# A change to a kernel

A Trainium2 kernel in raw Bass. Each change is traced through the code before it is run; then its result is given, and at the end why.

## The inputs

From the reference program:

~~~python
D_MODEL = 1024
BATCH = 1
SEQ = 512
DEPTH = 1
DEC_BATCH = 8
DEC_SEQ = 1
PAST_LEN = 4096
PAGE_SIZE = 128
DH = 64
HA = 8
KVA = 2
GA = HA // KVA
IDX_H = 4
IDX_D = 64
IDX_TOPK = 256
HB = 8
KVB = 2
GB = HB // KVB
CMP_LEN = 32
CMP_STRIDE = 16
CMP_HID = 64
SLC_LEN = 64
SLC_N = 16
WINDOW = 512
MEM_TOK = 256
HM = 4
DHM = 128
N_BUCKETS = 32
MAX_DIST = 128
N_KEYS = 128
N_EXPERTS = N_KEYS * N_KEYS
PEER_HEADS = 8
PEER_DK = 128
PEER_TOPK = 16
MIX_W = 512
N_BRANCH = 3
Q_BLOCK = 128
SLC_Q_BLOCK = 32
PEER_BLOCK = 128
EPS = 1e-6
IN_SPLITS = (('q_a', HA * DH), ('kv_a', KVA * 2 * DH), ('q_idx', IDX_H * IDX_D), ('w_idx', IDX_H), ('k_idx', IDX_D), ('q_b', HB * DH), ('kv_cmp', KVB * 2 * DH), ('kv_slc', KVB * 2 * DH), ('kv_win', KVB * 2 * DH), ('g_nsa', HB * 3), ('q_m', HM * DHM))
IN_W = sum(n for _, n in IN_SPLITS)
kernel_name = 'hybrid_dsa_nsa_mem_peer_step'
~~~

The reference program's inputs, by name, type and shape:

~~~text
x_prompt: float32 [1, 512, 1024]
x_sample: float32 [8, 1, 1024]
mem_prompt: float32 [1, 256, 1024]
cache_a_kv: float32 [320, 128, 2, 2, 64]
cache_a_kidx: float32 [320, 128, 64]
cache_cmp_kv: float32 [320, 128, 2, 2, 64]
cache_slc_kv: float32 [320, 128, 2, 2, 64]
cache_win_kv: float32 [8, 512, 2, 2, 64]
cache_mem_kv: float32 [8, 256, 4, 2, 128]
page_table: int32 [8, 32]
ln_mix: float32 [1024]
w_in: float32 [1024, 2908]
g_qa: float32 [64]
g_ka: float32 [64]
g_qb: float32 [64]
g_kcmp: float32 [64]
g_kslc: float32 [64]
g_kwin: float32 [64]
g_qm: float32 [128]
g_km: float32 [128]
rel_table: float32 [32, 16]
w_cmp1: float32 [2, 32, 64, 64]
w_cmp2: float32 [2, 64, 64]
cmp_pe: float32 [2, 32, 64]
ln_mem: float32 [1024]
w_mem_kv: float32 [1024, 1024]
w_gate: float32 [1024, 3072]
w_branch: float32 [3, 512, 1024]
w_out: float32 [1024, 1024]
ln_ffn: float32 [1024]
w_pq: float32 [1024, 1024]
sub_keys: float32 [2, 128, 64]
u_tab: float32 [16384, 1024]
v_tab: float32 [16384, 1024]
~~~

## The kernel

This version passes the check below. Parts that the changes do not touch are left out, as marked.

~~~python
import math
from contextlib import ExitStack, contextmanager
import numpy as np
import concourse.bass as bass
from concourse import mybir
F32 = mybir.dt.float32
U32 = mybir.dt.uint32
I32 = mybir.dt.int32
ALU = mybir.AluOpType
ACT = mybir.ActivationFunctionType
AX = mybir.AxisListType.X
P = 128
D = 1024
KD = D // P
NPOOL = 320
SEQ, DB, PAST, PAGE = 512, 8, 4096, 128
NPAGE = PAST // PAGE
TP = SEQ // P
NT = TP + 1
ROWS = [P] * TP + [DB]
NCOL = SEQ + DB
DH, HQ, KV, GRP = 64, 8, 2, 4
IH, TOPA_P, TOPA_S = 4, 128, 256
STRIDE, HID = 16, 64
NCH_S, NCH_P = PAST // STRIDE, SEQ // STRIDE
NCMP_S, NCMP_P = NCH_S - 1, NCH_P - 1
OCT = 8
BLK, NBLK, NSEL = 64, PAST // 64, 16
WIN, MEM, HM, DHM = 512, 256, 4, 128
NB = 32
HP, NKEY, PTOP = 8, 128, 16
# ... lines 32 to 34 left out
Q_A, KV_A, Q_I, W_I, K_I = 0, 512, 768, 1024, 1028
Q_B, KV_C, KV_S, KV_W, G_N, Q_M, IN_W = 1092, 1604, 1860, 2116, 2372, 2396, 2908
# ... lines 37 to 40 left out
    half = NB // 2
# ... lines 42 to 46 left out
class Chain:
    def __init__(self, eng, sem):
        self.eng, self.sem, self.n = eng, sem, 0
# ... lines 50 to 53 left out
    def need(self, count):
        self.eng.wait_ge(self.sem, count)
    def link(self, ins):
# ... lines 57 to 66 stand in the diff
def adds_on_vector(n):
    step, m = n + LAG, n % (HP * PTOP)
    if m < SETTLE + 2:
        return n >= HP * PTOP
    if m == SETTLE + 2:
        return False
    retrieving = RETRIEVE_HALF + RETRIEVE_NEXT + MERGE + 2 * TURN + 2 * LINEAR + NORM
# ... lines 74 to 80 stand in the diff
    return by_dve, dve_upto, [n + 1 - dve_upto[n] for n in range(len(by_dve))]
ENGINES = ("tensor", "vector", "scalar", "gpsimd", "sync")
class Stage:
# ... lines 84 to 90 left out
            def _(eng):
                for _ in f(eng) or ():
                    pass
# ... lines 94 to 103 left out
class Beside:
    def __init__(self, ended):
        self.ended, self.stages, self.before = ended, {name: [] for name in ENGINES}, 0
        self.now = {name: None for name in ENGINES}
        self.next_step = 0
        self.to_clear, self.live = [], []
    def stage(self, first, last, give_back, counted=True):
        return SideStage(self, first, last, give_back, counted)
    def reuse(self, sems):
# ... lines 113 to 137 left out
        self.beside, self.first, self.last, self.taken = beside, first, last, 0
# ... lines 139 to 155 left out
        self.clears, self.beside.to_clear = self.beside.to_clear, []
        return self
    def __exit__(self, *error):
        clears, work = self.clears, self.sync_program
# ... lines 160 to 167 left out
class Kernel:
    def __init__(self, nc, ins, outs, scratch):
        self.nc, self.i, self.o, self.s = nc, ins, outs, scratch
        self.beside = None
        self.ctx = ExitStack()
        self.live = []
    def sem(self, name):
        live = self.live if self.beside is None else self.beside.live
        live.append(self.nc.alloc_semaphore(name=name))
        return live[-1]
    def gather_sem(self, name):
        self.live.append(self.nc.alloc_semaphore(name=name))
        return self.live[-1]
# ... lines 181 to 183 left out
    def block(self, steps=1, apart=False):
# ... lines 185 to 194 left out
        steps = list(range(end)) + [10 ** 9]
# ... lines 196 to 199 left out
            def _(sp):
                for s in steps:
                    for lane in lanes:
                        lane.advance("sync", sp, s)
            @block.gpsimd
            def _(pool):
                for s in steps:
                    for lane in lanes:
                        lane.advance("gpsimd", pool, s)
            @block.tensor
            def _(pe):
                for s in steps:
                    for lane in lanes:
                        lane.advance("tensor", pe, s)
            @block.scalar
            def _(act):
                for s in steps:
                    for lane in lanes:
                        lane.advance("scalar", act, s)
            @block.vector
            def _(dve):
                for s in steps:
                    for lane in lanes:
                        lane.advance("vector", dve, s)
# ... lines 224 to 233 left out
    def sb(self, name, shape, dt=F32, ctx=None):
        return (ctx or self.ctx).enter_context(self.nc.sbuf_tensor(name, shape, dt))
    def ps(self, name, shape, ctx, dt=F32):
# ... lines 237 to 247 left out
            def _(pool):
                pool.memset(ident[:], 0.0).then_inc(zero_done, 1)
                pool.memset(self.eps[:], EPS)
                pool.wait_ge(zero_done, 1)
                pool.affine_select(out=ident[:], in_=ident[:], compare_op=ALU.not_equal, fill=1.0, base=0,
                                   pattern=[[-1, P]], channel_multiplier=1).then_inc(ident_done, 1)
# ... lines 254 to 258 left out
            def _(sp):
                for n, name in enumerate(("g_qa", "g_ka", "g_qb", "g_kcmp", "g_kslc", "g_kwin")):
                    sp.dma_start(g64[:, n, :], i[name].partition_broadcast(P)).then_inc(gains_in, 16)
                for n, name in enumerate(("g_qm", "g_km")):
                    sp.dma_start(g128[:, n, :], i[name].partition_broadcast(P)).then_inc(gains_in, 16)
            @block.vector
            def _(dve):
                yield 1.0
                dve.wait_ge(gains_in, 8 * 16)
                dve.tensor_scalar_mul(g64[:, 0, :], g64[:, 0, :], -DH ** -0.5).then_inc(scaled, 1)
                dve.tensor_scalar_mul(g64[:, 2, :], g64[:, 2, :], -DH ** -0.5).then_inc(scaled, 1)
    def norm_rows(self, tag, load, gain, rows, out_t, keep=None, space=None, steps=NORM):
        nc, ident = self.nc, self.ident
        nt = len(rows)
        ctx = ExitStack()
# ... lines 274 to 291 left out
                def _(sp):
                    if from_dram:
                        for t, r in enumerate(rows):
                            sp.dma_start(x[:r, t, :], load[t]).then_inc(x_in[t], 16)
                    sp.dma_start(gb[:], gain.partition_broadcast(P)).then_inc(g_in, 16)
# ... lines 297 to 344 left out
    def linear(self, tag, xt, rows, weights, width, out, add=None, also=(), loaded=None, space=None, step=512, steps=LINEAR, ahead=()):
        nc = self.nc
        nt = len(rows)
        chunks = [(c, min(step, width - c)) for c in range(0, width, step)]
        ctx = ExitStack()
# ... lines 350 to 395 left out
                def _(act):
                    if add is None:
                        yield from evacuate(act, 0, lambda e, o, p, t, c0, n: e.copy(o, p), even_out)
# ... lines 399 to 409 left out
    def norm_heads(self, tag, x, rows, groups, space=None, steps=1, after=None):
        nc = self.nc
        heads = sum(g[1] for g in groups)
        ctx = ExitStack()
# ... lines 414 to 449 left out
                def _(act):
                    yield 0.45
                    act.wait_ge(sums_done, 1)
                    act.activation(ss[:], ss[:], ACT.Sqrt).then_inc(root_done, 1)
    def transposes(self, tag, batches, steps=TURN, waits=(), store=None):
        nc, ident = self.nc, self.ident
        ctx = ExitStack()
# ... lines 457 to 486 left out
                def _(act):
                    for u in range(0, len(batches), 2):
                        yield min(1.0, 0.8 * (u + 1.2) / n_batch)
                        act.wait_ge(tr_done, u + 1)
                        act.copy(batches[u][0], bank(u)).then_inc(act_out, 1)
                @block.vector
                def _(dve):
                    for u in range(1, len(batches), 2):
                        yield min(1.0, 0.8 * (u + 1.2) / n_batch)
                        dve.wait_ge(tr_done, u + 1)
                        dve.tensor_copy(batches[u][0], bank(u)).then_inc(dve_out, 1)
    def copies(self, tag, pairs, done=None, steps=1):
# ... lines 499 to 501 left out
            def _(sp):
                with self.nc.allow_non_contiguous_dma(reason="small rows"):
                    for dst, src in pairs:
                        sp.dma_start(dst, src).then_inc(done, 16)
                sp.wait_ge(done, 16 * len(pairs))
# ... lines 507 to 534 left out
        self.vals = self.sb("values", [P, NT, 3, KV, DH], F32, ctx)
        self.w_idx = self.sb("index_weights", [P, NT, IH], F32, ctx)
        self.g_nsa = self.sb("branch_gates", [P, NT, 3 * HQ], F32, ctx)
        self.new_score = self.sb("new_key_score", [DB, 1], F32, ctx)
# ... lines 539 to 548 left out
        work = ExitStack()
# ... lines 550 to 552 left out
        tmp = ExitStack()
# ... lines 554 to 566 left out
        tables, rows, first = self.lanes = lane["tables"], lane["rows"], lane["first"]
# ... lines 568 to 571 left out
        words, late = (x.rearrange("p a b -> p (a b)") for x in (self.ht[:], self.o_rest))
# ... lines 573 to 585 left out
        self.beside = tables
        tables.next_step = 10
# ... lines 588 to 590 left out
        tables.next_step = 13
# ... lines 592 to 597 left out
        self.beside = first
        first.next_step = 45
        self.compress_prompt(turned, hidden)
        self.compressed = first.before
        self.beside = rows
        with self.nc.psum_tensor("bank_pad_2", [P, 4, 512], F32):
            self.store_and_turn()
        self.beside = None
# ... lines 606 to 611 left out
        pairs = []
# ... lines 613 to 630 left out
        words = self.vals[:].rearrange("p a b c d -> p (a b c d)")
        sq, first, sums = words[:, :512], 512, []
        for _, _, groups in chunks:
# ... lines 634 to 636 left out
        ctx = ExitStack()
# ... lines 638 to 657 left out
                def _(sp):
                    load(sp, 0)
# ... lines 660 to 662 left out
                def _(sp):
                    for j in range(1, nj):
                        if j >= 2:
                            yield (j - 1) / nj
                            sp.wait_ge(mm_done, (j - 1) * NT)
                        load(sp, j)
# ... lines 669 to 750 left out
        ctx = ExitStack()
# ... lines 752 to 767 left out
                def _(pool):
                    pool.wait_ge(self.lanes[2].ended, self.compressed)
                    for t, r in enumerate(ROWS):
                        for n, c0 in enumerate((KV_A, KV_S, KV_W)):
                            src = pr[:r, t, c0:c0 + 256].rearrange("p (g s) -> p g s", g=KV)[:, :, DH:]
                            pool.tensor_copy(vals[:r, t, n], src).then_inc(kept, 1)
                        pool.tensor_copy(w_idx[:r, t, :], pr[:r, t, W_I:W_I + IH]).then_inc(kept, 1)
                @block.scalar
                def _(act):
                    for t, r in enumerate(ROWS):
                        act.activation(g_nsa[:r, t, :], pr[:r, t, G_N:G_N + 3 * HQ], ACT.Sigmoid).then_inc(gated, 1)
# ... lines 779 to 793 left out
        words = self.ht[:].rearrange("p a b -> p (a b)")
# ... lines 795 to 812 left out
        nt = PAST // P + 1
        width, NBANK = nt * P, 4
        words = self.ht[:].rearrange("p a b -> p (a b)")
# ... lines 816 to 826 left out
        ctx = ExitStack()
# ... lines 828 to 830 left out
                self.sem(f"bias_{n}") for n in ("loaded", "iota", "hot", "rep", "mm", "out", "chain", "stored", "row_even", "row_odd"))
# ... lines 832 to 850 left out
                def _(pool):
                    pool.wait_ge(self.mixed_in, 2 * NT)
                    pool.iota(dist_i, pattern=[[-1, width]], base=PAST, channel_multiplier=0).then_inc(iota_done, 1)
# ... lines 854 to 953 left out
            def _(pool):
                for n in range(2):
                    pool.memset(w1[n], 0.0).then_inc(zeroed, 1)
                pool.memset(w2[:], 0.0).then_inc(zeroed, 1)
# ... lines 958 to 973 left out
            def _(pe):
                pe.wait_ge(self.cmp_weights_in, 8 * 16)
                for k in range(2 * STRIDE):
                    if k % 4 == 0:
                        yield 0.9 * k / (2 * STRIDE)
                    last = pe.matmul(pp[:, 0:1], w1[k // STRIDE][:, k % STRIDE, :], pe_t[:, k:k + 1], start=(k == 0), stop=(k == 2 * STRIDE - 1))
                last.then_inc(peh_mm, 1)
            @block.vector
            def _(dve):
                yield 1.0
                dve.wait_ge(peh_mm, 1)
                dve.tensor_copy(peh[:], pp[:, 0:1]).then_inc(peh_done, 1)
# ... lines 986 to 990 left out
        words = self.vals[:].rearrange("p a b c d -> p (a b c d)")
# ... lines 992 to 1039 left out
            def _(act):
                yield 0.58
                act.wait_ge(hid_mm, 1)
                act.activation(hid[:, :, :n], hp, ACT.Gelu_apprx_tanh, bias=peh[:, 0:1]).then_inc(hid_done, 1)
                yield 0.8
                act.wait_ge(sq_sum, 1)
                act.activation(ss[:n], ss[:n], ACT.Sqrt).then_inc(root_done, 1)
# ... lines 1047 to 1080 left out
            def _(dve):
                dve.memset(w2[:], 0.0).then_inc(zeroed, 1)
# ... lines 1083 to 1094 left out
    def compress_samples(self, tmp, wts, weights, part):
# ... lines 1096 to 1099 left out
        NBUF, HALF = 3, NCH_S // 2
# ... lines 1101 to 1276 left out
        ctx = ExitStack()
# ... lines 1278 to 1282 left out
    def bias_of(self, head, first, count, step=1):
        last = SEQ - 1 - first
# ... lines 1285 to 1287 left out
        ctx = ExitStack()
# ... lines 1289 to 1297 left out
                def _(sp):
                    for n in (2, 3, 0, 1):
                        sp.dma_start(self.bias_t[:, 4 * n:4 * n + 4, :], bass.AP(self.s["bias_back"].tensor, 1 + 640 * 4 * n, [[1, P], [640, 4], [1, SEQ]])).then_inc(bias_in, 16)
# ... lines 1301 to 1310 left out
                def _(act):
                    for u, (t, h) in enumerate(units):
                        nk = P * (t + 1)
                        act.wait_ge(mm, u + 1)
                        if u >= 2:
                            act.wait_ge(add_done, u - 1)
                        act.activation(pos[:, u % 2, :nk], sp_[:, u % 2, :nk], ACT.Relu).then_inc(relu_done, 1)
                @block.gpsimd
                def _(pool):
                    for t in range(1, TP):
                        pool.wait_ge(add_done, IH * t)
                        diag = work[:, t - 1, P * t:P * t + P]
                        pool.affine_select(out=diag, in_=diag, compare_op=ALU.is_ge, fill=NEG, base=0,
                                           pattern=[[-1, P]], channel_multiplier=1).then_inc(causal_done, 1)
# ... lines 1325 to 1357 left out
    def attend_prompt(self):
        nc, ht, ident = self.nc, self.ht, self.ident
        ctx = ExitStack()
# ... lines 1361 to 1373 left out
        with ctx:
# ... lines 1375 to 1387 left out
            N = n // 2
# ... lines 1389 to 1561 left out
    def sample_attention(self):
        words = self.side_space()
# ... lines 1564 to 1567 left out
        with picked:
# ... lines 1569 to 1571 left out
            tmp = ExitStack()
            with tmp:
                weights = self.sample_compress_weights(tmp, wts)
                self.index_scores()
                self.recycle()
                indexed = main.before
                self.aside.next_step = main.next_step
                self.compress_samples(tmp, wts, weights, part)
# ... lines 1580 to 1586 stand in the diff
            self.recycle()
            self.sample_selected(phys, past_ix, is_new, placed)
            self.recycle()
# ... lines 1590 to 1597 left out
    def fill_constants(self):
        nc, i = self.nc, self.i
        own, group, heads = self.own_mask, self.group_of, self.heads_of
        words = self.ht[:].rearrange("p a b -> p (a b)")
# ... lines 1602 to 1607 left out
        loaded, made, chain = self.sem("sc_loaded"), self.sem("sc_made"), self.sem("sc_chain")
        with self.block(3) as block:
            @block.sync
            def _(sp):
                sp.dma_start(pages_i, bass.AP(i["page_table"].tensor, 0, [[0, P], [1, DB * NPAGE]])).then_inc(loaded, 16)
                with nc.allow_non_contiguous_dma(reason="the table of pages"):
                    for q in range(16):
                        src = bass.AP(i["page_table"].tensor, q, [[0, 8], [16, 2 * DB]])
                        sp.dma_start(page_of[8 * q:8 * q + 8, :], src).then_inc(loaded, 16)
# ... lines 1617 to 1666 left out
    def attend_samples(self, tag, nk, q0, qz, keys, values, acc, turned=True, waits=(), bias_t=None, bias=None, own=None, own_bias=0,
# ... lines 1668 to 1670 left out
        BH = DB * HQ
        tiles = [(j, min(P, nk - P * j)) for j in range(-(-nk // P))]
        nt = len(tiles)
        nown = DB if own is not None else 0
        units = [(b, j, m) for b in range(DB) for j, m in tiles]
        tmp = ExitStack()
# ... lines 1677 to 1851 left out
    def sample_selected(self, phys, past_ix, is_new, placed):
        outer, ctx = ExitStack(), ExitStack()
        with outer:
# ... lines 1855 to 1860 left out
            with ctx:
                sl_bias_in, windowed = self.sample_dsa(ctx, sl_rows, sl_bias, sl_bias_rows, qz, nsa, bank, phys, past_ix, is_new, placed)
            self.recycle()
            self.sample_slc(sl_rows, sl_bias, sl_bias_in, qz, nsa, windowed)
    def sample_dsa(self, ctx, sl_rows, sl_bias, sl_bias_rows, qz, nsa, bank, phys, past_ix, is_new, placed):
            nc, i, s = self.nc, self.i, self.s
            kv = self.sb("da_kv", [P, 2, DB, KV * 2 * DH], F32, ctx)
# ... lines 1868 to 1874 left out
            queries = self.spread_queries(qz, qa, placed)
            compared = []
            windowed = self.sample_window(ctx, qz, nsa, queries, compressed, compared)
            self.sample_memory(bank, queries)
            rows_at = self.beside.next_step
            landed = self.gather("da_rows", [(kv[:, n // DB, n % DB, :], i["cache_a_kv"].rearrange("n p w -> (n p) w"), phys[:, n:n + 1]) for n in range(2 * DB)]
                                 + [(bias[:, n // DB, n % DB, :], s["bias_pos"], past_ix[:, n:n + 1]) for n in range(2 * DB)], apart=True, steps=DSA_ROWS,
                                 behind=placed)
            self.attend_samples("cm_at", NCMP_S, HQ, qz, keys=lambda b: self.kc_t[:, b, :NCMP_S],
                                values=lambda b, j: self.vc[:min(P, NCMP_S - P * j), b, j].rearrange("p g d -> p (g d)"), acc=nsa, turned=False,
# ... lines 1885 to 1891 stand in the diff
            ones = self.sb("da_ones", [P, DB * HQ], F32, ctx)
            hits = self.sb("da_hits", [DB * HQ, 2 * DB], F32, ctx)
            hit = self.sb("da_hit", [DB * HQ, DB], F32, ctx)
            with nc.psum_tensor("da_h_ps", [P, 512], F32) as h_ps, self.block() as block:
                @block.vector
                def _(dve):
# ... lines 1898 to 1900 left out
                    for sem, count in landed:
                        dve.wait_ge(sem, count)
                    flat = bias[:].rearrange("p j b h -> p (j b) h")[:, :, :HQ]
                    m = is_new[:].unsqueeze(2).to_broadcast([P, 2 * DB, HQ])
# ... lines 1905 to 1911 left out
                def _(pe):
                    pe.wait_ge(was_new, 1)
                    pe.matmul(h_ps[:DB * HQ, :2 * DB], ones[:], is_new[:], start=True, stop=True).then_inc(new_self, 1)
            self.attend_samples("da_at", TOPA_S, 0, qa, keys=lambda b, j: kv[:, j, b, :KV * DH],
                                values=lambda b, j: kv[:, j, b, KV * DH:], acc=out_a,
# ... lines 1917 to 1924 stand in the diff
            def _(pool):
                if behind:
                    pool.wait_ge(*behind)
# ... lines 1928 to 1934 stand in the diff
        return landed
    def index_scores(self):
        nc, i, s, ident = self.nc, self.i, self.s, self.ident
        ctx = ExitStack()
        NU, NBUF = 2 * DB, 4
        with ctx:
# ... lines 1941 to 1948 left out
            ch_in = [self.gather_sem(f"is_ch_in{n}") for n in range(NBUF)]
            w_in, q_done, turned, act_out, dve_out, scored, sum_done, chain, stored = (self.sem(f"is_{n}") for n in (
                "w_in", "q", "turned", "act_out", "dve_out", "scored", "sum", "chain", "stored"))
            with self.block(INDEX) as block:
                @block.sync
                def _(sp):
                    sp.dma_start(w[:].rearrange("p b h -> p (b h)"), bass.AP(s["w8"].tensor, 0, [[0, P], [1, DB * IH]])).then_inc(w_in, 16)
                    sp.wait_ge(sum_done, NU)
                    sp.dma_start(s["score"].rearrange("b (h c t) -> c (b h) t", h=2, t=STRIDE), sc[:]).then_inc(stored, 16)
                    sp.wait_ge(stored, 16)
# ... lines 1959 to 2030 left out
    def select_keys(self, ctx, ready):
        nc, s = self.nc, self.s
        banks = ExitStack()
        NC, NSEG = 2 * DB, P // DB
        W = PAST // NSEG
        LOWEST = -3e38
        with banks:
# ... lines 2038 to 2059 left out
            le = self.sb("sk_le", [P, 2, DB, NSEG], F32, ctx)
# ... lines 2061 to 2068 left out
            (work_in, padded, chain, iota_done, merged, moved_in, cand_ready, cand_out, bar_ready, bar_out, bar_in, counted, summed,
             spread_done, off_done) = (self.sem(f"sk_{n}") for n in (
                 "work_in", "padded", "chain", "iota", "merged", "moved", "cand", "cand_out", "bar", "bar_out", "bar_in", "counted",
# ... lines 2072 to 2100 stand in the diff
                        pool.wait_ge(sem, value)
                    pool.iota(grid_i[:], pattern=[[1, P]], base=1024, channel_multiplier=-1).then_inc(iota_done, 1)
                    pool.iota(col_i[:], pattern=[[P, 2], [0, DB]], base=0, channel_multiplier=1).then_inc(iota_done, 1)
                    pool.iota(seg_i[:], pattern=[[0, 1]], base=0, channel_multiplier=1).then_inc(iota_done, 1)
                @block.tensor
                def _(pe):
                    yield 0.88
                    pe.wait_ge(counted, 1)
                    pe.matmul(sum_ps[:, 0:1], same[:], count[:, 0:1], start=True, stop=True)
                    pe.matmul(sum_ps[:, 1:2], before[:], count[:, 1:2], start=True, stop=True).then_inc(summed, 1)
# ... lines 2111 to 2114 left out
                def _(dve):
                    c = Chain(dve, chain)
                    for sem, value in ready:
                        dve.wait_ge(sem, value)
                    dve.memset(work[:, W:W + 1], LOWEST).then_inc(padded, 1)
                    dve.memset(ones[:], 1.0).then_inc(padded, 1)
# ... lines 2121 to 2197 left out
    def place_keys(self, chosen, phys, past_ix, is_new):
        picked, t_f, t_i, page, hot = chosen
        chain2 = self.sem("sk_chain2")
        with self.block(3) as block:
            @block.vector
            def _(dve):
                c = Chain(dve, chain2)
                for sem, count in picked:
                    dve.wait_ge(sem, count)
# ... lines 2207 to 2213 left out
                for j in range(2):
                    cols = slice(DB * j, DB * j + DB)
                    c.link(dve.tensor_tensor(hot[:], page[:, 0, cols].unsqueeze(2).to_broadcast(full),
                                             self.iota32[:].unsqueeze(1).to_broadcast(full), ALU.is_equal))
# ... lines 2218 to 2221 left out
    def sample_slc(self, rows, bias, bias_in, qz, nsa, windowed):
        i = self.i
        ctx = ExitStack()
        NG = DB * KV
# ... lines 2226 to 2235 stand in the diff
                def _(dve):
# ... lines 2237 to 2243 stand in the diff
        return self.kc_t[:].rearrange("p b n -> p (b n)"), self.vc[:].rearrange("p b j g d -> p (b j g d)")
    def pick_blocks(self, prob, rows, bias_rows):
        BH, NG = DB * HQ, DB * KV
        ctx = ExitStack()
        with ctx:
            pad = self.sb("pb_pad", [BH, NCH_S + 1], F32, ctx)
            imp = self.sb("pb_imp", [BH, 2, NBLK], F32, ctx)
            work = self.sb("pb_work", [NG, NBLK], F32, ctx)
            best = self.sb("pb_best", [NG, 2, 8], F32, ctx)
            blk = self.sb("pb_blk", [NG, NSEL], U32, ctx)
            parts = self.sb("pb_parts", [NG, 2, NSEL], U32, ctx)
            pf = self.sb("pb_pf", [NG, 2, NSEL], F32, ctx)
            blkf = self.sb("pb_blkf", [NG, NSEL], F32, ctx)
# ... lines 2257 to 2268 left out
            with self.block(8) as block:
                @block.sync
                def _(sp):
                    sp.dma_start(pages_i[:], bass.AP(self.i["page_table"].tensor, 0, [[NPAGE, DB], [0, KV], [1, NPAGE]])).then_inc(pages_in, 16)
# ... lines 2273 to 2329 left out
    def side_space(self):
        return self.xT[:].rearrange("p a b -> p (a b)")
# ... lines 2332 to 2337 left out
        self.beside = self.aside
        self.aside.next_step = lane.next_step
# ... lines 2340 to 2342 left out
            def _(pool):
                pool.wait_ge(*compressed)
                pool.dma_start(key_rows, i["win_keys"]).then_inc(rows_in, 16)
                pool.dma_start(value_rows, i["win_values"]).then_inc(rows_in, 16)
# ... lines 2347 to 2349 left out
        self.beside = lane
# ... lines 2351 to 2353 left out
        mt, BH, RING, W = MEM // P, DB * HM, 4, HM * MEM
        ring = self.side_space()[:, :RING * W].rearrange("p (r w) -> p r w", w=W)
        words = self.vals[:].rearrange("p a b c d -> p (a b c d)")
        qz = words[:, :BH * BH].rearrange("p (a b) -> p a b", b=BH)
# ... lines 2358 to 2363 left out
        self.beside = self.aside
# ... lines 2365 to 2407 left out
            def _(act):
                yield 0.52
                act.wait_ge(soft_in, 1)
                act.activation(pr, l_ps, ACT.Exp, bias=mx, scale=DHM ** -0.5, accum_out=sm).then_inc(exp_done, 1)
# ... lines 2412 to 2431 left out
        self.beside = lane
    def finish_rows(self, tag, x_t, o_t, rows, load_x, h, xf, save=None, last=False, early=False, late=False):
        nt, i = len(rows), self.i
        t_view = o_t[:, :KD]
# ... lines 2436 to 2442 stand in the diff
                weights = (wg, wb)
                out_w = (wg, [self.sem(f"{tag}_out_in{b}") for b in range(2)])
                pq_w = ([wb[:].rearrange("p a k n -> p (a k) n"), wg[0]], [self.sem(f"{tag}_pq_in{b}") for b in range(2)])
                def half(name, b):
                    return i[name][:, 512 * b:512 * b + 512].rearrange("(k p) n -> p k n", p=P)
                after = [(4, wg[0], half("w_out", 0), out_w[1][0]), (5, wg[1], half("w_out", 1), out_w[1][1]), (5, pq_w[0][0], half("w_pq", 0), pq_w[1][0])]
                then = [(nt, wg[0], half("w_pq", 1), pq_w[1][1])]
            mixed = self.sb(f"{tag}_mixed", [P, nt, D], F32, tmp)
            turn_steps, linear_steps, norm_steps = (LAST_TURN, LAST_LINEAR, LAST_NORM) if last else (TURN, LINEAR, NORM)
            def turn(name, dst, store=None):
                self.transposes(f"{tag}_{name}", [(dst[:, 4 * q:4 * q + 4, P * t:P * t + r], [mixed[:r, t, P * k:P * k + P] for k in range(4 * q, 4 * q + 4)])
# ... lines 2454 to 2460 stand in the diff
            if late:
                h, h_in = self.sb(f"{tag}_h", [P, nt, D], F32, tmp)[:], self.sem(f"{tag}_h_in")
# ... lines 2463 to 2465 left out
                    sp.wait_ge(h_in, 16 * nt)
            turn("mixed", t_view, load_h)
# ... lines 2468 to 2474 stand in the diff
        o, n = (self.o_first, t) if t < FIRST_TILES else (self.o_rest, t - FIRST_TILES)
        return o[:, :, P * n:P * n + P]
    def finish_prompt(self, tag, t0, t1, h, o_t, late=False):
        self.finish_rows(tag, self.xT[:, :, P * t0:P * t1], o_t, ROWS[t0:t1], self.xs[t0:t1], h, self.xf_prompt[:, t0:t1],
                         save=self.s["h"][P * t0:P * t1].rearrange("(t p) d -> p t d", p=P), early=t0 == 0, late=late)
    def heads_space(self, first, shape):
        words = self.ht[:].rearrange("p a b -> p (a b)")
        return words[:, first:first + shape[0] * shape[1]].rearrange("p (a b) -> p a b", b=shape[1])
    def prompt_experts(self):
        ctx = ExitStack()
        with ctx:
# ... lines 2486 to 2494 left out
            keys = self.sb("pk_sk_t", [P, NKEY], F32, ctx)
# ... lines 2496 to 2533 left out
        xf = self.sb("xf", [P, 1, D], F32, ctx)
# ... lines 2535 to 2537 left out
    def merge(self, tag, xT, oT, rows, mixed, also, weights=None, after=(), samples=False):
        nc, i = self.nc, self.i
        nt, depth = len(rows), 2
        ctx = ExitStack()
        jobs = [(q, c) for q in range(2) for c in range(3)]
        units = [(j, t) for j in range(len(jobs)) for t in range(nt)]
        with ctx:
# ... lines 2545 to 2559 left out
            with self.block(MERGE) as block:
# ... lines 2561 to 2585 left out
                def _(pe):
                    for u, (j, t) in enumerate(units):
# ... lines 2588 to 2612 left out
                        last.then_inc(branch_mm, 1)
# ... lines 2614 to 2627 left out
                def _(dve):
                    ch = Chain(dve, chain)
                    for u, (j, t) in enumerate(units):
                        q, c = jobs[j]
                        r = rows[t]
                        m = mixed[:r, t, 512 * q:512 * q + 512]
                        yield min(1.0, 0.1 + 0.8 * (u + 1.3) / U)
                        dve.wait_ge(sig_done, u + 1)
                        dve.wait_ge(branch_mm, u + 1)
                        if c == 0:
                            dve.tensor_tensor(m, sig[:r, u % 2, :], u_ps[:r, u % 2, :], ALU.mult).then_inc(sum_done, 1)
                        else:
                            if u:
# ... lines 2641 to 2653 stand in the diff
            gate_in, branch_mm, chain, also_done = (self.sem(f"{tag}_mg_{n}") for n in ("gate_in", "branch_mm", "chain", "also"))
            remembered = self.aside.ended, self.aside.before
            with self.block(LAST_MERGE) as block:
                @block.sync
                def _(sp):
                    for j, (q, c) in enumerate(jobs):
                        sp.dma_start(wb[:, j], i["w_branch"][c, :, 512 * q:512 * q + 512].rearrange("(k p) n -> p k n", p=P)).then_inc(w_in[j], 16)
                    for dst, src in also:
# ... lines 2662 to 2667 stand in the diff
                    for j, (q, c) in enumerate(jobs):
                        yield 0.3 + 0.5 * j / J
                        if j == 0:
                            pe.wait_ge(*remembered)
                        pe.wait_ge(w_in[j], 16)
                        for k in range(4):
                            last = pe.matmul(u_ps[:, j, :], oT[:, 4 * c + k, :], wb[:, j, k, :], start=(k == 0), stop=(k == 3))
                        last.then_inc(branch_mm, 1)
                @block.vector
                def _(dve):
                    ch = Chain(dve, chain)
                    for j, (q, c) in enumerate(jobs):
                        m = mixed[:, 512 * q:512 * q + 512]
# ... lines 2681 to 2683 left out
                        dve.wait_ge(branch_mm, j + 1)
# ... lines 2685 to 2689 left out
    def retrieval(self, tag, q_t, rows, ctx, keys, idx_done, t0=0, halves=False):
# ... lines 2691 to 2698 left out
        cand = self.sb(f"{tag}_pk_cand", [P, HP, PTOP, PTOP], F32, ctx)
# ... lines 2700 to 2814 left out
            def _(sp):
                sp.dma_start(part["keys_t"][:], i["sub_keys"]).then_inc(keys_in, 16)
            @block.tensor
            def _(pe):
                pe.wait_ge(keys_in, 16)
                part["scores"](pe, 0)
            @block.scalar
            def _(act):
                part["keep"](act, 0)
                part["soft"](act, 0, heads)
            @block.vector
            def _(dve):
                for _ in part["pick"](dve, 0, heads):
                    pass
                part["gate"](dve, 0, heads)
# ... lines 2830 to 2833 left out
            def _(act):
                yield 1.0
                part["soft"](act, 0, heads)
            @block.vector
            def _(dve):
                for m, _ in enumerate(part["pick"](dve, 0, heads)):
                    yield min(m / STEPS, 1.0)
                part["gate"](dve, 0, heads)
# ... lines 2842 to 2845 left out
            def _(pe):
                for n in range(n_rest):
                    yield n / n_rest
                    part["scores"](pe, tile + n)
            @block.scalar
            def _(act):
                for n in range(n_rest):
                    yield n / n_rest
                    part["keep"](act, tile + n)
                    yield (n + 1) / n_rest
                    part["soft"](act, tile + n)
            @block.vector
            def _(dve):
                for n in range(n_rest):
                    for m, _ in enumerate(part["pick"](dve, tile + n)):
                        yield min(n + m / STEPS, n + 1) / n_rest
                    yield (n + 1) / n_rest
                    part["gate"](dve, tile + n)
    def mix_prompt(self, idx, gate, dots, coef, pair, x, y, diag, y_ps, chosen, beside, aside, merged):
# ... lines 2865 to 2876 left out
        def u(n):
            return pair(n)[:, :D]
        def v(n):
            return pair(n)[:, D:]
        with nc.Block() as block:
# ... lines 2882 to 2889 stand in the diff
                            pool.wait_ge(chosen, t + 1 + (1 if s else 0))
                        if s == ROW_MOVES:
                            pool.wait_ge(beside.ended, merged)
# ... lines 2893 to 2898 left out
                        pool.indirect_dma_start(out=pair(s), out_offset=None, in_=i["uv_tab"],
                                                in_offset=bass.IndirectOffsetOnAxis(ap=idx[:, t, m:m + 1], axis=0)).then_inc(pair_in[s % NBUF], 16)
                beside.advance("gpsimd", pool, 10 ** 9)
# ... lines 2902 to 2991 left out
            def _(sp):
                for s in list(range(end)) + [10 ** 9]:
                    beside.advance("sync", sp, s)
                    aside.advance("sync", sp, s)
    def expert_samples(self, y, xf, keys_t, iota_f):
        nc, i, ident = self.nc, self.i, self.ident
        N, HALF, AT = PTOP // 2, P // 2, P + DB
        ctx = ExitStack()
# ... lines 3000 to 3224 left out
~~~

## The check

Each version is built for the chip and then run in the instruction-level simulator with its race detector on. The run must end, and the outputs must be finite and agree with the reference within bounds. A version can fail by a data race, a semaphore race, a deadlock, NaN or inf, wrong values, a read of memory that it has not written, or a refusal by the build. The simulator fills memory that was never written with NaN and refuses most reads of bytes that still belong to an earlier tile.

## Change 1, to the kernel above

~~~diff
--- before.py
+++ after.py
@@ -57,10 +57,11 @@
         self.need(self.put(ins))
 FIRST_TILES = 2
 RETRIEVE_HALF, RETRIEVE_NEXT, MERGE, TURN, LINEAR, NORM, RETRIEVE_LAST = 22, 40, 64, 4, 16, 9, 64
-INDEX, COMPRESS, SELECT, PICKED = 28, 72, 50, 16
-WIN_AT, MEMORY, CMP_AT, DSA_ROWS, DSA_AT, SEL_AT = 16, 60, 14, 30, 18, 44
-LAST_MERGE, LAST_TURN, LAST_LINEAR, LAST_NORM, LAST_ROWS = 10, 3, 10, 6, 34
-GATHERED, MIXED = 10, 28
+INDEX, COMPRESS, SELECT, PICKED = 28, 72, 44, 14
+WIN_AT, MEMORY, CMP_AT, DSA_ROWS, DSA_AT, SEL_ROWS, SEL_AT = 16, 60, 14, 26, 18, 12, 40
+LAST_MERGE, LAST_TURN, LAST_LINEAR, LAST_NORM, LAST_ROWS = 10, 3, 10, 6, 30
+GATHERED, MIXED = 8, 25
+LANDING, BEHIND = 5, 3
 ROW_MOVES = 200
 NBUF, NDIAG = 7, 4
 LAG, SETTLE, RELOAD = 3, 4, 60
@@ -74,7 +75,8 @@
     indexing = retrieving + RETRIEVE_LAST
     if step < RETRIEVE_HALF + RETRIEVE_NEXT or retrieving <= step < indexing:
         return False
-    return step < indexing + INDEX or m % 2 == 0
+    beside_search = indexing + INDEX <= step < indexing + INDEX + COMPRESS
+    return not beside_search or m % 2 == 0
 def v_counts():
     by_dve = [adds_on_vector(n) for n in range(TP * HP * PTOP)]
     dve_upto = [sum(by_dve[:n + 1]) for n in range(len(by_dve))]
@@ -1580,7 +1582,7 @@
                 self.beside = self.aside
                 with ExitStack() as sk:
                     chosen = self.select_keys(sk, [(main.ended, indexed)])
-                    self.aside.next_step += PICKED
+                    self.aside.next_step += PICKED + LANDING + 4
                     self.place_keys(chosen, phys, past_ix, is_new)
                 placed = self.aside.ended, self.aside.before
                 self.beside = main
@@ -1885,7 +1887,7 @@
                                 waits=lambda b: [queries], bias=self.bias_cmp, prob=prob, gate=self.gate_bh[:, 0:1], add=False, steps=CMP_AT, scoring=0.3)
             compared.append((self.beside.ended, self.beside.before))
             self.pick_blocks(prob, sl_rows, sl_bias_rows)
-            self.beside.next_step = rows_at + DSA_ROWS
+            self.beside.next_step = rows_at + DSA_ROWS + LANDING
             sl_bias_in = self.gather("sl_bias_rows", [(sl_bias[:, BLK * n:BLK * n + BLK], s["bias_head"].rearrange("h (b t) -> (h b) t", t=BLK), sl_bias_rows[:, n:n + 1])
                                                       for n in range(NSEL)], apart=True, steps=18)
             chain, was_new, old_self, new_self = (self.sem(f"da_{n}") for n in ("chain", "was_new", "old_self", "new_self"))
@@ -1917,8 +1919,8 @@
                                 waits=lambda b: landed if b == 0 else (), bias_t=lambda j: bias_a[:, DB * j:DB * j + DB].rearrange("p b h -> p (b h)"), own=0, own_bias=0, own_mask=own_hit,
                                 out0=0, steps=DSA_AT, scoring=0.4)
             return sl_bias_in, windowed
-    def gather(self, tag, jobs, depth=4, apart=False, steps=None, behind=None):
-        sems = [self.gather_sem(f"{tag}_in{n}") for n in range(min(depth, len(jobs)))]
+    def gather(self, tag, jobs, depth=4, apart=False, steps=None, behind=None, sems=None):
+        sems = sems or [self.gather_sem(f"{tag}_in{n}") for n in range(min(depth, len(jobs)))]
         landed = [(sem, 16 * len(range(n, len(jobs), depth))) for n, sem in enumerate(sems)]
         with self.block(steps or len(jobs) * 3 // 7, apart) as block:
             @block.gpsimd
@@ -1928,7 +1930,7 @@
                 for n, (dst, table, rows) in enumerate(jobs):
                     yield n / len(jobs)
                     pool.indirect_dma_start(out=dst, out_offset=None, in_=table,
-                                            in_offset=bass.IndirectOffsetOnAxis(ap=rows, axis=0)).then_inc(sems[n % depth], 16)
+                                            in_offset=bass.IndirectOffsetOnAxis(ap=rows, axis=0)).then_inc(sems[n * len(sems) // len(jobs) if len(sems) == DB else n % depth], 16)
                 if not apart:
                     for sem, count in landed:
                         pool.wait_ge(sem, count)
@@ -2072,29 +2074,29 @@
                  "summed", "spread", "off"))
             LEVELS = 4
             with self.block(SELECT) as block:
-                @block.sync
-                def _(sp):
+                @block.scalar
+                def _(act):
                     for sem, value in ready:
-                        sp.wait_ge(sem, value)
-                    sp.dma_start(work[:, :W], bass.AP(s["score"].tensor, 0, [[W, NSEG], [PAST, DB], [1, W]])).then_inc(work_in, 16)
+                        act.wait_ge(sem, value)
+                    act.dma_start(work[:, :W], bass.AP(s["score"].tensor, 0, [[W, NSEG], [PAST, DB], [1, W]])).then_inc(work_in, 16)
                     with nc.allow_non_contiguous_dma(reason="one score of each sample"):
-                        sp.wait_ge(padded, 1)
-                        sp.dma_start(work[P - DB:P, W:W + 1], self.new_score[:]).then_inc(work_in, 16)
+                        act.wait_ge(padded, 1)
+                        act.dma_start(work[P - DB:P, W:W + 1], self.new_score[:]).then_inc(work_in, 16)
                         for n in range(LEVELS):
                             half = P >> (n + 1)
-                            yield 0.61 + 0.2 * n / LEVELS
-                            sp.wait_ge(merged, n + 1)
+                            yield 0.62 + 0.2 * n / LEVELS
+                            act.wait_ge(merged, n + 1)
                             src = best if n == 0 else ping[:, 0]
-                            sp.dma_start(moved[:half, :], src[half:2 * half, :]).then_inc(moved_in, 16)
+                            act.dma_start(moved[:half, :], src[half:2 * half, :]).then_inc(moved_in, 16)
                             if n == 0:
-                                sp.wait_ge(cand_ready, 1)
-                                sp.dma_start(s["cand"], best_t[:]).then_inc(cand_out, 16)
-                        yield 0.82
-                        sp.wait_ge(bar_ready, 1)
-                        sp.dma_start(s["bar"].unsqueeze(1), bar8[:]).then_inc(bar_out, 16)
-                        sp.wait_ge(bar_out, 16)
-                        sp.dma_start(bar[:], bass.AP(s["bar"].tensor, 0, [[0, NSEG], [1, DB], [1, 1]])).then_inc(bar_in, 16)
-                        sp.wait_ge(cand_out, 16)
+                                act.wait_ge(cand_ready, 1)
+                                act.dma_start(s["cand"], best_t[:]).then_inc(cand_out, 16)
+                        yield 0.83
+                        act.wait_ge(bar_ready, 1)
+                        act.dma_start(s["bar"].unsqueeze(1), bar8[:]).then_inc(bar_out, 16)
+                        act.wait_ge(bar_out, 16)
+                        act.dma_start(bar[:], bass.AP(s["bar"].tensor, 0, [[0, NSEG], [1, DB], [1, 1]])).then_inc(bar_in, 16)
+                        act.wait_ge(cand_out, 16)
                 @block.gpsimd
                 def _(pool):
                     for sem, value in ready:
@@ -2226,10 +2228,12 @@
         with ctx:
             kv_new = self.sb("sl_kv", [P, NG - 2 * KV, OCT * 2 * DH], F32, ctx)
             old = [x.rearrange("p (g w) -> p g w", g=KV) for x in self.compressed_space()]
+            kv_in = [self.gather_sem(f"sl_rows_in{b}") for b in range(DB)]
             rows_of = [kv_new[:, n:n + KV] for n in range(0, NG - 2 * KV, KV)] + old
             kv = [x.rearrange("p g (d c j) -> p c j (g d)", c=2, j=OCT) for x in rows_of]
             self.gather("sl_gather", [(rows_of[n // KV][:, n % KV], i["cache_slc_kv"].rearrange("n q w -> (n q) w"), rows[:, n:n + 1]) for n in range(NG)],
-                        steps=8, behind=windowed)
+                        depth=DB, sems=kv_in, apart=True, steps=8, behind=windowed)
+            self.beside.next_step += SEL_ROWS
             dropped = self.sem("sl_dropped")
             with self.block() as block:
                 @block.vector
@@ -2237,7 +2241,7 @@
                     for sem, count in bias_in:
                         dve.wait_ge(sem, count)
                     dve.memset(bias[:, BLK * (NSEL - 1):], NEG).then_inc(dropped, 1)
-            self.attend_samples("sl_at", NSEL * BLK, HQ, qz, keys=lambda b, j: kv[b][:, 0, j], values=lambda b, j: kv[b][:, 1, j], acc=nsa,
+            self.attend_samples("sl_at", NSEL * BLK, HQ, qz, keys=lambda b, j: kv[b][:, 0, j], values=lambda b, j: kv[b][:, 1, j], acc=nsa, waits=lambda b: [(kv_in[b], 16 * KV)],
                                 bias=bias.rearrange("p (q i) -> p i q", i=OCT), own=1, own_bias=1, own_mask=self.own_mask, gate=self.gate_bh[:, 1:2],
                                 add=True, behind=[windowed], out0=4, steps=SEL_AT, scoring=0.65)
     def compressed_space(self):
@@ -2436,7 +2440,16 @@
         tmp = ExitStack()
         with tmp:
             out_w = pq_w = None
-            weights, after, then = None, [], []
+            weights, after, then, blocks = None, [], [], None
+            if last:
+                blocks = self.sb(f"{tag}_blocks", [P, 6, 4, 512], F32, tmp)
+                pairs = [blocks[:, 2 * n:2 * n + 2].rearrange("p a k n -> p (a k) n") for n in range(3)]
+                out_w = (pairs[:2], [self.gather_sem(f"{tag}_out_in{b}") for b in range(2)])
+                pq_w = ([pairs[2], pairs[0]], [self.gather_sem(f"{tag}_pq_in{b}") for b in range(2)])
+                after = [(2, out_w[0][0], i["w_out"][:, :512].rearrange("(k p) n -> p k n", p=P), out_w[1][0]),
+                         (4, out_w[0][1], i["w_out"][:, 512:].rearrange("(k p) n -> p k n", p=P), out_w[1][1]),
+                         (6, pq_w[0][0], i["w_pq"][:, :512].rearrange("(k p) n -> p k n", p=P), pq_w[1][0])]
+                then = [(1, pq_w[0][1], i["w_pq"][:, 512:].rearrange("(k p) n -> p k n", p=P), pq_w[1][1])]
             if early:
                 wg = [self.first_w[:], self.sb(f"{tag}_wg", [P, KD, 512], F32, tmp)[:]]
                 wb = self.sb(f"{tag}_wb", [P, 2, 4, 512], F32, tmp)
@@ -2454,7 +2467,7 @@
                                                   for t, r in enumerate(rows) for q in range(2)], store=store, steps=turn_steps)
             also = ([] if late else [(h[:r, t, :], load_x[t]) for t, r in enumerate(rows)])
             if last:
-                self.merge_samples(tag, o_t, mixed[:DB, 0, :], also)
+                self.merge_samples(tag, o_t, mixed[:DB, 0, :], also, blocks, after)
             else:
                 self.merge(tag, x_t, o_t, rows, mixed, also, weights=weights, after=after, samples=not early)
             load_h = None
@@ -2468,7 +2481,11 @@
             self.linear(f"{tag}_out", t_view, rows, i["w_out"], D, h, add=h, loaded=out_w, ahead=then, steps=linear_steps)
             if not early:
                 self.recycle()
-            self.norm_rows(f"{tag}_ffn", h, i["ln_ffn"], rows, t_view, keep=xf, steps=norm_steps)
+            space = None
+            if last:
+                words = self.side_space()
+                space = h, xf, words[:, :D], words[:, D:2 * D], self.sb(f"{tag}_ffn_ss", [P, nt], F32, tmp)
+            self.norm_rows(f"{tag}_ffn", h, i["ln_ffn"], rows, t_view, keep=xf, space=space, steps=norm_steps)
             self.linear(f"{tag}_pq", t_view, rows, i["w_pq"], D, mixed, also=[(save, h)] if save is not None else (), loaded=pq_w, steps=linear_steps)
             turn("pq", x_t)
     def o_cols(self, t):
@@ -2641,13 +2658,12 @@
                                 dve.wait_ge(sum_done, u)
                             ch.link(dve.tensor_tensor(sig[:r, u % 2, :], sig[:r, u % 2, :], u_ps[:r, u % 2, :], ALU.mult))
                             dve.tensor_tensor(m, m, sig[:r, u % 2, :], ALU.add).then_inc(sum_done, 1)
-    def merge_samples(self, tag, oT, mixed, also):
+    def merge_samples(self, tag, oT, mixed, also, wb, after):
         i = self.i
         ctx = ExitStack()
         jobs = [(q, c) for q in range(2) for c in range(3)]
         J = len(jobs)
         with ctx:
-            wb = self.sb(f"{tag}_mg_wb", [P, J, 4, 512], F32, ctx)
             gate8 = self.side_space()[:DB, :J * 512].rearrange("p (j n) -> p j n", n=512)
             u_ps = self.ps(f"{tag}_mg_u_ps", [DB, J, 512], ctx)
             w_in = [self.sem(f"{tag}_mg_w_in{n}") for n in range(J)]
@@ -2662,6 +2678,10 @@
                         sp.dma_start(dst, src).then_inc(also_done, 16)
                     sp.wait_ge(*remembered)
                     sp.dma_start(gate8, self.s["gate8"].rearrange("j b n -> b j n")).then_inc(gate_in, 16)
+                    for count, dst, src, loaded in after:
+                        yield 0.3 + 0.5 * count / J
+                        sp.wait_ge(branch_mm, count)
+                        sp.dma_start(dst, src).then_inc(loaded, 16)
                     sp.wait_ge(also_done, 16 * len(also))
                 @block.tensor
                 def _(pe):
@@ -2882,8 +2902,8 @@
             @block.gpsimd
             def _(pool):
                 for s in range(end):
-                    beside.advance("gpsimd", pool, s)
-                    aside.advance("gpsimd", pool, s)
+                    beside.advance("gpsimd", pool, s - BEHIND)
+                    aside.advance("gpsimd", pool, s - BEHIND)
                     if s < NS:
                         t, m = at(s)
                         if m == 0 or s == SLOTS // 2:
~~~

### Trace

**Step 1. Hunks in order.**
- Constants: SELECT 44, PICKED 14, DSA_ROWS 26, SEL_AT 40, LAST_ROWS 30, GATHERED 8 and MIXED 25 change; SEL_ROWS 12, LANDING 5 and BEHIND 3 are new.
- `adds_on_vector`: alternation is confined to the COMPRESS window.
- `place_keys` starts at `PICKED + LANDING + 4`.
- `sl_bias_rows` gather starts LANDING later.
- `gather`: optional `sems`, with a second index rule when `len(sems) == DB`.
- `select_keys`: the DMA program moves from sync to scalar; fractions 0.61 to 0.62 and 0.82 to 0.83.
- `sample_slc`: eight `kv_in` semaphores, `apart=True`, `next_step += SEL_ROWS`, and `waits` in `sl_at`.
- `finish_rows`, `last`: `blocks` [P,6,4,512] is lent to the merge, then refilled with `w_out` and `w_pq`; the norm works in given space.
- `merge_samples`: takes `wb` and `after`.
- `mix_prompt`: Pool advances the lanes at `s - BEHIND`.

**Step 2. Adds.** `by_dve` and `dve_upto` derive from one function in `v_counts`, so the wait counts of both adding engines follow the new split. No buffer moves with it.

**Step 3. Gather counts.** With `depth=DB` and 16 jobs, `range(n, 16, 8)` has two members, so each `landed` count is 32. The increment goes to `sems[n * 8 // 16]`: jobs 0 and 1 to 0, 6 and 7 to 3, 14 and 15 to 7. `rows_of[n // KV]` uses the same b = n // 2. The wait `(kv_in[b], 16 * KV)` asks for 32, which only both transfers in full can supply. The Trainium skill's DMA page says only a full increment means landed; 32 is the total, so sharing one semaphore between two transfers is harmless. Gathers with four semaphores keep `n % depth`.

**Step 4. Does `apart=True` uncover `kv_new` or the rows?** Pool no longer waits for landing, so every reader must. Keys and values are the readers, and `waits=lambda b` is the route `da_at` already uses for both its keys and values. `dropped` touches only `bias`, covered by `bias_in`. The destinations were da_kv's space, with other buffers of that context, and `kc_t`/`vc`, read by earlier stages of the lane or, for the window's buffers, covered by `behind=windowed`. The stage entry is left out; however `sl_bias_rows`, also apart and with no `behind`, reads indices that `pick_blocks` has just made, which requires an apart stage to start after its predecessors. All eight b are waited on in `sl_at` before the context closes.

**Step 5. Step budget of that gather.** `next_step` is set by hand from `rows_at` after an apart gather, so apart does not advance it; `+= SEL_ROWS` supplies 12. Pool issues 8 steps, 3 late: done by relative step 11, before `sl_at`. Closed.

**Step 6. Does the scalar queue suit the search's DMAs?** ACT is an HWDGE issuer, and the copies are plain SBUF/DRAM ones without a cast. Every wait moved along: `ready`, `padded`, `merged`, `cand_ready`, `bar_ready`, `bar_out`, `cand_out`. Consumers still wait on `work_in`, `moved_in`, `bar_in`. The bar's store and reload are ordered by `act.wait_ge(bar_out, 16)`, not by the queue. No second `@block.scalar` is visible in this block.

**Step 7. Could ACT now block a partner?** ACT waits for `merged` at 0.62, 0.67, 0.72, 0.77 of 44 steps, about 27, 29, 32, 34, and for `bar_ready` at about 36.5. A cycle needs DVE to produce `merged` at a step later than ACT's wait while DVE waits on ACT between, in `compress_samples` or elsewhere. DVE's own yields in the search are left out, so no cycle can be shown. The fractions were moved later, which lessens ACT's waiting. This remains open but without a demonstrated fault.

**Step 8. Pool three steps behind: can DVE and Pool wait in a ring?** A lane item of step k is issued at s = k + 3, after row gather k + 2. That gather takes slot (k + 2) mod 7, last used by row k − 5, whose add stands at k − 5 + LAG = k − 2. Engines reach k − 2 before any lane wait at k, so the ring does not close; two steps remain. For s = 0 the argument is −3 and no stage begins that early; the last `advance(..., 10 ** 9)` drains the lane.

**Step 9. Pool's own waits.** At s = 200 Pool waits for `merged`, taken after `finish_prompt`, whose stages occupy about steps 62 to 175, and Pool has advanced to 197. `chosen` at s = 64, 128 and 256 belongs to retrievals ending near 22, 62 and 239. Items delayed past those points are not their producers.

**Step 10. `place_keys` against `da_rows`.** With index end at S0, selection ends at S0 + 44, place starts at S0 + 67 and ends at S0 + 70. Main's compression runs to S0 + 72, and `da_rows` comes after it, so Pool's wait on `placed` is met by earlier-step work. The picked gather ends near S0 + 58, or 61 on Pool, six steps before DVE waits.

**Step 11. Refilling `blocks`.** `pairs[0]` is blocks 0 and 1, rewritten after `branch_mm` ≥ 2; `pairs[1]` after 4; `pairs[2]` after 6. `branch_mm` rides on each job's last matmul, and matmuls complete in order, so jobs 0 and 1 have finished reading at 2. Shapes: (a k) = 8 by 512 against 1024 rows / 128 = 8 by 512. `then` refills `pairs[0]` after one unit of the output linear; nt = 1, so chunk 0 is finished, the same rule as `(nt, wg[0], ...)`. Steps: sync waits at 0.47, 0.63, 0.8, while PE's jobs 1, 3, 5 stand at 0.38, 0.55, 0.72. PE needs `w_in`, whose transfers sync issues first, and `remembered`.

**Step 12. Do the load semaphores survive `recycle()`?** Loads cross it, since `pq_w` is filled before and waited on after. They are `gather_sem`, kept in `self.live`, not the lane's list. Both `out_in` and both `pq_in` are passed through `loaded`.

**Step 13. Norm space.** `words[:, :2 * D]` is `xT`, which held `gate8`; the merge has ended by the norm, and the aside's ring is covered by `remembered`. `turn("pq", x_t)` writes only after the norm and the second linear. `h` and `xf` are the input and `keep`. The unpacking is left out; the arity cannot be checked.

**Step 14. Space.** `blocks` is 48 KiB, what the merge already took beside `mixed`; it now stays through the linears, which receive loaded weights instead of their own. The total cannot be formed.

**Step 15. Weighing.** The riskiest new access is the refill of `blocks` under the merge, closed by `sp.wait_ge(branch_mm, count)`; next is the per-sample read of `kv`, closed by `(kv_in[b], 16 * KV)`. A hang through ACT in the search remains an open possibility, and nothing printed forces it. The forecast is that the version passes.

Verdict before the run: it passes the check (chance of passing: 77 in 100).

### Result

The version passed the check. It also gave the right result on a Trainium2 chip.

## Why change 1 passed

A near version failed with a semaphore race:

~~~text
SemaphoreRace: SP (I-24293) clears semaphore 155:fs_pq_in0 from 16 to 0 but is not ordered after these increments of it, which may then land after it:
  SP (I-24281) (incremented it to 16)
~~~

From that version to this one:

~~~diff
--- before.py
+++ after.py
@@ -2445,6 +2445,6 @@
                 blocks = self.sb(f"{tag}_blocks", [P, 6, 4, 512], F32, tmp)
                 pairs = [blocks[:, 2 * n:2 * n + 2].rearrange("p a k n -> p (a k) n") for n in range(3)]
-                out_w = (pairs[:2], [self.sem(f"{tag}_out_in{b}") for b in range(2)])
-                pq_w = ([pairs[2], pairs[0]], [self.sem(f"{tag}_pq_in{b}") for b in range(2)])
+                out_w = (pairs[:2], [self.gather_sem(f"{tag}_out_in{b}") for b in range(2)])
+                pq_w = ([pairs[2], pairs[0]], [self.gather_sem(f"{tag}_pq_in{b}") for b in range(2)])
                 after = [(2, out_w[0][0], i["w_out"][:, :512].rearrange("(k p) n -> p k n", p=P), out_w[1][0]),
                          (4, out_w[0][1], i["w_out"][:, 512:].rearrange("(k p) n -> p k n", p=P), out_w[1][1]),
~~~

The easiest break was the life of a semaphore across a clear. The third load in `after` increments `pq_w[1][0]` during the samples' merge, but its wait comes only in the second linear, which gets `loaded=pq_w`. Between them stands `if not early: self.recycle()`, and the samples do not go through `early`.

A name made by `self.sem` joins `self.beside.live` when a lane is set. One made by `gather_sem` always joins `self.live`. The body of `recycle` is left out, but the near version shows its effect: with `self.sem`, "SP (I-24293) clears semaphore 155:fs_pq_in0 from 16 to 0", not ordered after the increment by I-24281. No printed wait on `fs_pq_in0` comes before that clear, and its value 16 was still needed. On a chip the later wait would likely never be met; not run.

The line that keeps it right is `pq_w = ([pairs[2], pairs[0]], [self.gather_sem(f"{tag}_pq_in{b}") for b in range(2)])`. The rule comes from the message and the code: a clear must be ordered after every earlier increment, and a count needed later must not be cleared.

The buffers hold too: `sp.wait_ge(branch_mm, count)` stands before each of the three refills of `blocks` in `after`, and the Trainium skill's TensorE page says matmuls complete in program order. The fourth refill, in `then`, is issued by `linear`, whose wait is left out.

The trace in hindsight. The forecast was right. Step 12 decided it: it asked whether the loads' semaphores survive `recycle()` and closed on `gather_sem` and `self.live`, the very lines the near version lacks. Step 11 closed the refills of `blocks`. Recounted, 44 steps give 27.3, 29.5, 31.7, 33.9 and 36.5, and `blocks` is 48 KiB.

Step 4 guessed when an apart stage starts. Step 9 relied on retrieval counts that are left out, step 13 on the norm's unpacking, and step 14 on how `linear` treats loaded weights. The pass settles, for the run tested, step 7's doubt about ACT blocking the search, step 13's arity and step 14's space; the correct chip result supports the same on the device.

To carry over. When a load is issued early, before a bulk clear of a lane's semaphores, and its wait comes after that clear, check in which list its semaphore was registered and whether the clear reaches it.
